# Chunk-inverse doubling in the mixing phase: evacuation of the transposed inverse from PSUM moves from VectorE to ScalarE

A Trainium2 kernel in raw Bass, reviewed for correctness before it was run.

## The reference

~~~python
import jax, jax.numpy as jnp
from jax import lax
import numpy as np
D_MODEL = 1024
BATCH = 1
SEQ = 512
DEPTH = 1
N_META = 16
HEAD_DIM = 64
SB_HEADS = D_MODEL // (2 * HEAD_DIM)
RW_HEADS = D_MODEL // (2 * HEAD_DIM)
SB_WIDTH = SB_HEADS * HEAD_DIM
RW_WIDTH = RW_HEADS * HEAD_DIM
DECAY_LORA = 64
AAA_LORA = 64
GATE_LORA = 128
RW_SHIFT_WIDTH = 3 * RW_WIDTH + DECAY_LORA + AAA_LORA + GATE_LORA
P_IN = 3 * SB_WIDTH + RW_SHIFT_WIDTH + 2 * D_MODEL
D_FF = -(-8 * D_MODEL // (3 * 256)) * 256
Q_BLOCK = 128
RMS_EPS = 1e-6
GN_EPS = 64e-5
kernel_name = 'hybrid_stickbreak_rwkv7_block'
def rms_norm(x, g):
    xf = x.astype(jnp.float32)
    y = xf * lax.rsqrt(jnp.mean(xf * xf, axis=-1, keepdims=True) + RMS_EPS)
    return (y * g.astype(jnp.float32)).astype(x.dtype)
def token_shift(p, mu):
    prev = jnp.pad(p, ((0, 0), (1, 0), (0, 0)))[:, :-1]
    return p + mu * (prev - p)
def sb_block(q_blk, q_pos, k, v):
    T = k.shape[2]
    z = jnp.einsum('bhqd,bhsd->bhqs', q_blk, k).astype(jnp.float32) * (HEAD_DIM ** -0.5)
    visible = jnp.arange(T)[None, :] < q_pos[:, None]
    neg_log_1m_beta = jnp.where(visible, jax.nn.softplus(z), 0.0)
    between = lax.cumsum(neg_log_1m_beta, axis=3, reverse=True) - neg_log_1m_beta
    weights = jnp.where(visible, jnp.exp(jax.nn.log_sigmoid(z) - between), 0.0)
    return jnp.einsum('bhqs,bhsd->bhqd', weights.astype(v.dtype), v)
def stick_breaking_attention(q, k, v):
    B, T, _ = q.shape
    S = T - N_META
    nb = S // Q_BLOCK
    to_heads = lambda t: t.reshape(B, T, SB_HEADS, HEAD_DIM).transpose(0, 2, 1, 3)
    q, k, v = to_heads(q), to_heads(k), to_heads(v)
    lead = sb_block(q[:, :, :N_META], jnp.arange(N_META), k, v)
    qb = q[:, :, N_META:].reshape(B, SB_HEADS, nb, Q_BLOCK, HEAD_DIM).transpose(2, 0, 1, 3, 4)
    starts = N_META + Q_BLOCK * jnp.arange(nb)
    body = lambda args: sb_block(args[0], args[1] + jnp.arange(Q_BLOCK), k, v)
    out = lax.map(body, (qb, starts))
    out = out.transpose(1, 2, 0, 3, 4).reshape(B, SB_HEADS, S, HEAD_DIM)
    o = jnp.concatenate([lead, out], axis=2)
    return o.transpose(0, 2, 1, 3).reshape(B, T, SB_WIDTH)
def rwkv7_scan(r, decay, k, v, kk, a):
    B, T, H, N = r.shape
    def step(S, inp):
        r_t, w_t, k_t, v_t, kk_t, a_t = inp
        sa = jnp.einsum('bhvk,bhk->bhv', S, -kk_t)
        S = (S * w_t[:, :, None, :] + sa[..., None] * (kk_t * a_t)[:, :, None, :]
             + v_t[..., None] * k_t[:, :, None, :])
        y = jnp.einsum('bhvk,bhk->bhv', S, r_t)
        return S, y
    xs = tuple(jnp.moveaxis(t, 1, 0) for t in (r, decay, k, v, kk, a))
    S0 = jnp.zeros((B, H, N, N), jnp.float32)
    _, ys = lax.scan(step, S0, xs)
    return jnp.moveaxis(ys, 0, 1)
def rwkv7_time_mix(r, k, v, xw, xa, xg, decay_up, decay_base, aaa_up, aaa_base, gate_up,
                   k_k, k_a, r_k, ln_gain, ln_bias):
    B, T, _ = r.shape
    f32 = jnp.float32
    heads = lambda t: t.astype(f32).reshape(B, T, RW_HEADS, HEAD_DIM)
    w_log = -jax.nn.softplus(-(decay_base + jnp.tanh(xw) @ decay_up)) - 0.5
    decay = jnp.exp(-jnp.exp(w_log.astype(f32)))
    a = jax.nn.sigmoid(aaa_base + xa @ aaa_up)
    g = jax.nn.sigmoid(xg) @ gate_up
    kk = heads(k * k_k)
    kk = kk / jnp.maximum(jnp.sqrt(jnp.sum(kk * kk, axis=-1, keepdims=True)), 1e-12)
    k = k * (1.0 + (a - 1.0) * k_a)
    rh, kh, vh, ah = heads(r), heads(k), heads(v), heads(a)
    y = rwkv7_scan(rh, heads(decay), kh, vh, kk, ah)
    mu = jnp.mean(y, axis=-1, keepdims=True)
    var = jnp.mean(jnp.square(y - mu), axis=-1, keepdims=True)
    y = ((y - mu) * lax.rsqrt(var + GN_EPS)).reshape(B, T, RW_WIDTH)
    y = y * ln_gain.astype(f32) + ln_bias.astype(f32)
    bonus = jnp.sum(rh * kh * r_k.astype(f32), axis=-1, keepdims=True) * vh
    y = (y + bonus.reshape(B, T, RW_WIDTH)) * g.astype(f32)
    return y.astype(r.dtype)
def setup_inputs(seed: int = 0) -> dict:
    key = jax.random.key(seed)
    ks = jax.random.split(key, 26)
    nrm = lambda k, shape, s: jax.random.normal(k, shape, jnp.float32) * s
    L = DEPTH
    return {
        'x': nrm(ks[0], (BATCH, SEQ, D_MODEL), 1.0),
        'meta_tokens': nrm(ks[1], (N_META, D_MODEL), 1.0),
        'norm_mix_pre': 1.0 + nrm(ks[2], (L, D_MODEL), 0.05),
        'norm_mix_post': 1.0 + nrm(ks[3], (L, D_MODEL), 0.05),
        'w_in': nrm(ks[4], (L, D_MODEL, P_IN), D_MODEL ** -0.5),
        'rw_shift_mu': jax.random.uniform(ks[5], (L, RW_SHIFT_WIDTH), jnp.float32),
        'rw_decay_up': nrm(ks[6], (L, DECAY_LORA, RW_WIDTH), 0.5 * DECAY_LORA ** -0.5),
        'rw_decay_base': jax.random.uniform(ks[7], (L, RW_WIDTH), jnp.float32, -6.0, -1.0),
        'rw_aaa_up': nrm(ks[8], (L, AAA_LORA, RW_WIDTH), AAA_LORA ** -0.5),
        'rw_aaa_base': nrm(ks[9], (L, RW_WIDTH), 0.1),
        'rw_gate_up': nrm(ks[10], (L, GATE_LORA, RW_WIDTH), GATE_LORA ** -0.5),
        'rw_k_k': 0.85 + nrm(ks[11], (L, RW_WIDTH), 0.1),
        'rw_k_a': 1.0 + nrm(ks[12], (L, RW_WIDTH), 0.1),
        'rw_r_k': nrm(ks[13], (L, RW_HEADS, HEAD_DIM), 0.1),
        'rw_ln_gain': 1.0 + nrm(ks[14], (L, RW_WIDTH), 0.05),
        'rw_ln_bias': nrm(ks[15], (L, RW_WIDTH), 0.02),
        'w_branch_sb': nrm(ks[16], (L, SB_WIDTH, D_MODEL), SB_WIDTH ** -0.5),
        'w_branch_rw': nrm(ks[17], (L, RW_WIDTH, D_MODEL), RW_WIDTH ** -0.5),
        'w_out': nrm(ks[18], (L, D_MODEL, D_MODEL), D_MODEL ** -0.5),
        'norm_ffn_pre': 1.0 + nrm(ks[19], (L, D_MODEL), 0.05),
        'norm_ffn_post': 1.0 + nrm(ks[20], (L, D_MODEL), 0.05),
        'w_ffn_gate': nrm(ks[21], (L, D_MODEL, D_FF), D_MODEL ** -0.5),
        'w_ffn_up': nrm(ks[22], (L, D_MODEL, D_FF), D_MODEL ** -0.5),
        'w_ffn_down': nrm(ks[23], (L, D_FF, D_MODEL), D_FF ** -0.5),
    }
def reference(x, meta_tokens, norm_mix_pre, norm_mix_post, w_in, rw_shift_mu, rw_decay_up,
              rw_decay_base, rw_aaa_up, rw_aaa_base, rw_gate_up, rw_k_k, rw_k_a, rw_r_k,
              rw_ln_gain, rw_ln_bias, w_branch_sb, w_branch_rw, w_out, norm_ffn_pre,
              norm_ffn_post, w_ffn_gate, w_ffn_up, w_ffn_down):
    B = x.shape[0]
    meta = jnp.broadcast_to(meta_tokens[None].astype(x.dtype), (B, N_META, D_MODEL))
    h = jnp.concatenate([meta, x], axis=1)
    cut = [3 * SB_WIDTH, 3 * SB_WIDTH + RW_SHIFT_WIDTH, 3 * SB_WIDTH + RW_SHIFT_WIDTH + D_MODEL]
    rw_cut = [RW_WIDTH, 2 * RW_WIDTH, 3 * RW_WIDTH, 3 * RW_WIDTH + DECAY_LORA,
              3 * RW_WIDTH + DECAY_LORA + AAA_LORA]
    for l in range(DEPTH):
        u = rms_norm(h, norm_mix_pre[l]) @ w_in[l]
        u_sb, u_rw, gate_sb, gate_rw = jnp.split(u, cut, axis=-1)
        sq, sk, sv = jnp.split(u_sb, 3, axis=-1)
        o_sb = stick_breaking_attention(sq, sk, sv)
        u_rw = token_shift(u_rw, rw_shift_mu[l])
        rr, rk, rv, rxw, rxa, rxg = jnp.split(u_rw, rw_cut, axis=-1)
        o_rw = rwkv7_time_mix(rr, rk, rv, rxw, rxa, rxg, rw_decay_up[l], rw_decay_base[l],
                              rw_aaa_up[l], rw_aaa_base[l], rw_gate_up[l], rw_k_k[l], rw_k_a[l],
                              rw_r_k[l], rw_ln_gain[l], rw_ln_bias[l])
        merged = (jax.nn.sigmoid(gate_sb) * (o_sb @ w_branch_sb[l])
                  + jax.nn.sigmoid(gate_rw) * (o_rw @ w_branch_rw[l]))
        h = h + rms_norm(merged @ w_out[l], norm_mix_post[l])
        f = rms_norm(h, norm_ffn_pre[l])
        f = (jax.nn.silu(f @ w_ffn_gate[l]) * (f @ w_ffn_up[l])) @ w_ffn_down[l]
        h = h + rms_norm(f, norm_ffn_post[l])
    return h[:, N_META:]
_drawn_inputs = setup_inputs
def setup_inputs(seed=0):
    import zlib
    import numpy as np
    out = dict(_drawn_inputs(seed))
    spreads = {}
    factors = {'rw_decay_up': 5.002, 'rw_aaa_base': 2.815, 'rw_ln_bias': 5.548}
    for name, (base, spread) in spreads.items():
        noise = np.random.default_rng([zlib.crc32(name.encode()), seed]).standard_normal(out[name].shape)
        drawn = base * np.exp(spread * noise) if base else spread * noise
        out[name] = __import__('jax').numpy.asarray(drawn.astype(out[name].dtype))
    for name, factor in factors.items():
        out[name] = (out[name] * factor).astype(out[name].dtype)
    return out
~~~

## The kernel before

This version passed the check below.

Parts that the change does not touch are left out, as marked.

~~~python
from contextlib import ExitStack
import concourse.bass as bass
from concourse import mybir
F32 = mybir.dt.float32
F32R = mybir.dt.float32r
U8 = mybir.dt.uint8
ALU = mybir.AluOpType
ACT = mybir.ActivationFunctionType
P = 128
D = 1024
SEQ = 512
META = 16
T = META + SEQ
HALF = T // 2
KT = D // P
HD = 64
PAIRS = 4
C = 64
PAD = C - META
NC_ = 1 + SEQ // C
TP = NC_ * C
LEVELS = 6
DFF = 2816
FT = DFF // P
QB = SEQ // P
RMS_EPS = 1e-6
GN_EPS = 64e-5
DEC = 0.6065306597126334
BIG_Z = 40.0
N_ZERO = 9
HIDDEN = -1e30
SQ, SK, SV, RR, RK, RV, XWA, XG, GSB, GRW = 0, 4, 8, 12, 16, 20, 24, 25, 26, 34
V_MU, V_DB, V_AB, V_KK, V_KA, V_RK, V_LG, V_LB = 0, 14, 18, 22, 26, 30, 34, 38
NVEC = 42
K_ID, K_TRI, K_CTRI, K_BLK, K_BDS, K_LE, K_RST = 0, 128, 256, 384, 512, 640, 704
NK = K_RST + T
NB = LEVELS * P
RAW = 4
SPL = 2
BLOCKS = (4, 0, 1, 2, 3)
ORDER = [("xwa", XWA, 0), ("xg", XG, 0)]
for _p in range(PAIRS):
    ORDER += [("r", RR + _p, _p), ("k", RK + _p, _p), ("v", RV + _p, _p), ("sk", SK + _p, _p)]
ORDER += [("sv", SV + _p, _p) for _p in range(PAIRS)] + [("sq", SQ + _p, _p) for _p in range(PAIRS)]
N_IN = len(ORDER)
AHEAD = 3
MERGE = []
for _j in range(KT + AHEAD):
    if _j >= AHEAD:
        MERGE += [("branch", _j - AHEAD)]
    if _j < KT:
        MERGE += [("gate_sb", _j), ("gate_rw", _j)]
U_MIX = N_IN
U_OUT = U_MIX + 3 * KT
U_FFN = U_OUT + KT
U_DOWN = U_FFN + 2 * FT
N_UNITS = U_DOWN + FT
N_FFN_LOOP = 2 * FT // RAW
assert U_FFN % SPL == 0 and 2 * FT % RAW == 0 and RAW % SPL == 0
PREP_PE = ["decay", "aaa", "norm", "bonus"]
PREP_ACT = ["sig", "aaa", "ksq", "inc", "inv", "exc", "rnorm"]
PREP_DVE = ["csum", "csum_x", "max", "recip", "kk", "kkn", "a", "bneg", "b", "k_a", "kmod", "rk", "bonus"]
PREP_POOL = ["chunk", "r", "k"]
INV_ITEMS = {"B": ([], [], [], ["b0", "b1"]),
             "A": (["A"], [], ["aab", "xt0", "arb"], ["ixt"]),
             **{f"W{_j}": ([f"W{_j}"], [f"w{_j}"], [], []) for _j in range(1, LEVELS)},
             **{f"Y{_j}": ([f"Y{_j}"], [], [f"xt{_j}"], []) for _j in range(1, LEVELS)},
             **{f"R{_j}": ([f"R{_j}"], [], [f"x{_j}"], []) for _j in range(LEVELS - 1)}}
SEQ_ITEMS = {"K": ([], [], [], ["k0", "k1", "a0", "a1", "kh", "bh"]),
             "F": (["F", "T0"], ["bh0", "bh1"], ["aak", "ark"], []),
             "T": (["T1", "T2"], ["kh0", "kh1"], ["v0", "v1"], []),
             "Z": (["Z"], ["z"], [], []),
             "SA": (["SA"], ["sa"], ["decay"], []),
             "S": (["OUT", "S"], ["out"], ["s"], [])}
ATT_ITEMS = {**{f"Q{_j}": ([f"Q{_j}"], [f"z{_j}"], [], [f"m{_j}"] if _j < 4 else []) for _j in range(5)},
             "M": ([], [], ["min1", "min0"], []),
             "E1": ([], ["exp1"], [], []), "E0": ([], ["exp0"], [], []),
             "L1": ([], ["ln1"], ["max1"], []), "L0": ([], ["ln0"], ["max0"], []),
             "H1": ([], [], ["hi1", "lo1"], []), "H0": ([], [], ["hi0", "lo0"], []),
             **{f"C{_j}": ([f"C{_j}"], [], [f"s{_j}"], []) for _j in range(5)},
             "V1": ([], ["w1"], [], []), "V0": ([], ["w0", "wm"], [], []),
             "O": (["O"], ["o"], [], [])}
ITEMS = {"inv": INV_ITEMS, "seq": SEQ_ITEMS, "att": ATT_ITEMS}
POST_PE = ["mean0", "mean1", "var0", "var1", "gate0", "gate1"]
POST_ACT = ["sq0", "sq1", "sqrt0", "sqrt1", "hi0", "hi1"]
POST_DVE = ["centre0", "centre1", "var0", "recip0", "var1", "recip1"] + \
           [f"{s}{i}" for i in range(2) for s in ("norm", "gain", "bonus", "out", "lo")]
TAIL_1 = [f"{s}{b}" for b in range(QB) for s in ("ms", "rec")] + \
         [f"{s}{b}" for b in range(QB) for s in ("z", "res")] + \
         [f"{s}{b}" for b in range(QB) for s in ("ms_f", "rec_f")] + [f"xn{b}" for b in range(QB)]
TAIL_FFN = ["silu", "act", "hi", "lo"]
TAIL_2 = [f"{s}{b}" for b in range(QB) for s in ("ms", "rec")] + \
         [f"{s}{b}" for b in range(QB) for s in ("z", "res")]
FFN_AT = len(TAIL_1)
LAST_AT = FFN_AT + FT * len(TAIL_FFN)
def after(steps, n, step):
    return n * len(steps) + steps.index(step) + 1
def mixing_order():
    heads = 2 * PAIRS
    att = [("att", 0, f"Q{j}") for j in range(5)]
    for h in range(heads):
        for s in ("M", "E1", "O-", "E0", "L1", "L0", "H1", "Q0", "H0", "C3", "Q1", "C2", "Q2", "C1", "Q3", "V1", "C0", "Q4", "C4", "V0"):
            if s == "O-":
                att += [("att", h - 1, "O")] if h else []
            elif s[0] == "Q":
                att += [("att", h + 1, s)] if h + 1 < heads else []
            else:
                att += [("att", h, s)]
    att += [("att", heads - 1, "O")]
    inverse = ["A", "R0"] + [f"{s}{j}" for j in range(1, LEVELS) for s in ("W", "Y", "R")][:-1]
    half = len(inverse) // 2
    rounds = half * (NC_ - 1) + len(inverse) + 2
    order = [("inv", 0, "B")]
    taken = 0
    for r in range(rounds):
        seq = []
        for c in range(NC_):
# ... lines 118 to 120 left out
            if c and r == half * c - 2:
                seq.append(("inv", c, "B"))
        lots = [[("inv", c, inverse[r - half * c]) for c in range(e, NC_, 2) if 0 <= r - half * c < len(inverse)]
                for e in range(2)] + [seq]
        for i, lot in enumerate(lots):
# ... lines 126 to 130 left out
MIXING = mixing_order()
MIX_PE, MIX_ACT, MIX_DVE, MIX_POOL = (
# ... lines 133 to 135 left out
def build(nc, x, meta, w_in, w_sb, w_rw, w_out, w_g, w_u, w_d, decay_up, aaa_up, gate_up,
          vecs, g_mix_pre, g_mix_post, g_ffn_pre, g_ffn_post, kf, kb, out):
    with ExitStack() as ctx:
        def sem(name):
            return ctx.enter_context(nc.semaphore(name))
# ... lines 141 to 143 left out
        def sb(name, shape, dt=F32):
            size = 1
            for n in shape[1:]:
                size *= n
            size *= 1 if dt == U8 else 4
            t = nc.alloc_sbuf_tensor_at(name, shape, dt, offset=cursor[0])
            cursor[0] += (size + 31) // 32 * 32
# ... lines 151 to 229 left out
        NS = 1280 + SEQ
# ... lines 231 to 270 left out
        psum = ctx.enter_context(nc.psum_tensor("psum", [P, 8, 512], F32))
# ... lines 272 to 275 left out
        def halves(ap):
            return ap.rearrange("p (a b) -> p a b", a=2)
        def quads(b, n):
            return psum[:, b, 0:PAIRS * n].rearrange("p (q n) -> p q n", q=PAIRS)
        ident_in = sem("ident_in")
# ... lines 281 to 351 left out
        def hi_unit(act, u):
            act.wait_ge(w_in_raw[u % RAW], landed(u))
            if u >= SPL:
                act.wait_ge(w_used, u - SPL + 1)
            nc.scalar.activation(w_hi[u % SPL][:], raw[u % RAW][:], ACT.Copy).then_inc(w_hi_done, 1)
        def lo_unit(dve, u):
            dve.wait_ge(w_hi_done, u + 1)
# ... lines 359 to 371 left out
        WIDTH = [SEQ - P * j for j in range(QB)] + [SEQ]
        OFF = [sum(WIDTH[:j]) for j in range(QB + 1)]
        KEYS = [(META + P * j, P) for j in range(QB)] + [(0, META)]
        PART = (slice(0, NS // 2), slice(NS // 2, NS))
        I0, I1 = (0, 2), (1, 3)
        S0, S1 = 4, 5
        CBANK, QBANK = 6, 7
# ... lines 379 to 383 left out
        def _(sp):
# ... lines 385 to 393 left out
            for dst, src in ((masks_f[:], kb), (consts[:, K_TRI:NK], kf[:, K_TRI:NK]), (lora[0:64, :], decay_up),
                             (lora[64:P, :], aaa_up), (gup[:], gate_up)):
                sp.dma_start(dst, src).then_inc(const_in, 16)
            for u in range(2, U_FFN):
                if u == U_OUT + RAW:
# ... lines 399 to 402 left out
                if u == U_MIX + 1:
                    sp.wait_ge(mix_pe, len(MIX_PE))
                load_unit(sp, u)
            with sp.Fori(0, N_FFN_LOOP) as i:
# ... lines 407 to 421 left out
        def _(pool):
# ... lines 423 to 430 left out
            for p in range(PAIRS):
# ... lines 432 to 434 left out
                pool.wait_ge(prep_dve, after(PREP_DVE, p, "kmod"))
                pool.wait_ge(prep_act, after(PREP_ACT, p, "inv"))
                g.tensor_tensor(kt[:, p, PAD:TP], kmod[:], p_inv[:], ALU.mult).then_inc(prep_pool, 1)
            pool.wait_ge(prep_pool, PAIRS * len(PREP_POOL))
# ... lines 439 to 449 left out
            for kind, n, item in MIXING:
# ... lines 451 to 455 left out
                if (kind, item) == ("inv", "B"):
                    if c:
                        pool.wait_ge(mix_pe, upto(MIX_PE, "inv", c - 1, "A"))
                    for i in range(2):
                        g.tensor_copy(top(b_bd, i), bt[i * C:(i + 1) * C, :, cols(c)]).then_inc(mix_pool, 1)
                if (kind, item) == ("inv", "A"):
                    if c >= 3:
                        pool.wait_ge(mix_pe, upto(MIX_PE, "seq", c - 3, "SA"))
                    g.tensor_copy(xt_bd[c % 3][:], ident.unsqueeze(1).to_broadcast([P, PAIRS, P])).then_inc(mix_pool, 1)
                if (kind, item) == ("seq", "K"):
                    pcb = pc[:, :, c:c + 1].to_broadcast([P, PAIRS, C])
                    if c:
                        pool.wait_ge(mix_pe, upto(MIX_PE, "seq", c - 1, "Z"))
                    for src, dst in ((kt, k_bd), (ar[:, 0], a_bd)):
                        for i in range(2):
                            g.tensor_copy(top(dst, i), src[i * C:(i + 1) * C, :, cols(c)]).then_inc(mix_pool, 1)
                    pool.wait_ge(mix_pool, upto(MIX_POOL, "seq", c, "a1"))
                    g.tensor_tensor(kt[:, :, cols(c)], kt[:, :, cols(c)], pcb, ALU.mult).then_inc(mix_pool, 1)
                    g.tensor_tensor(bt[:, :, cols(c)], bt[:, :, cols(c)], pcb, ALU.mult).then_inc(mix_pool, 1)
                if kind == "att" and item[0] == "Q" and item != "Q4":
                    j = int(item[1])
                    pool.wait_ge(mix_act, upto(MIX_ACT, "att", h, f"z{j}"))
                    d = zs[h % 2][:, OFF[j]:OFF[j] + P]
                    g.affine_select(out=d, in_=d, compare_op=ALU.is_gt, fill=HIDDEN, base=0,
# ... lines 480 to 488 left out
        LATE = late_items()
# ... lines 490 to 497 left out
        def _(act):
            s_ = nc.scalar
            def norm_hi(n, width, c0):
                for h in range(2):
                    act.wait_ge(n_tp, n + h + 1)
                    s_.activation(h_hi[:, 4 * h:4 * h + 4, c0:c0 + width], quads((n + h) % 4, width),
                                  ACT.Copy).then_inc(n_hi, 1)
            def square(i):
                b = BLOCKS[i]
                n = META if b == 4 else P
                act.wait_ge(x_in[b], 16)
                s_.activation(xn[b][0:n, :], xb[b][0:n, :], ACT.Square,
# ... lines 510 to 525 left out
            act.wait_ge(vec_tp, 1)
            s_.activation(vcol[:, 0:NVEC], psum[:, 7, 0:NVEC], ACT.Copy).then_inc(vec_ok, 1)
            hi_unit(act, 1)
            n_shift = 0
            for u, (kind, f, p) in enumerate(ORDER):
# ... lines 531 to 534 left out
                if kind in ("xwa", "xg", "r", "k", "v"):
                    if n_shift >= 3:
                        act.wait_ge(shifted, n_shift - 2)
                    s_.activation(halves(stage[n_shift % 3][:, 1:T + 1]), ps, ACT.Copy).then_inc(in_out, 1)
                    n_shift += 1
                elif kind == "sk":
                    s_.activation(halves(kT[:, p, :]), ps, ACT.Copy).then_inc(in_out, 1)
                elif kind == "sv":
                    if p >= 2:
                        act.wait_ge(v_tp, p - 1)
                    s_.activation(halves(vst[p % 2][:]), ps, ACT.Copy).then_inc(in_out, 1)
                else:
                    s_.activation(qT[:, p, :], bank(2 * (u % 2)), ACT.Copy, scale=HD ** -0.5).then_inc(in_out, 1)
                if u + 2 != U_MIX + 1:
                    hi_unit(act, u + 2)
# ... lines 550 to 559 left out
                    if q:
                        act.wait_ge(prep_dve, after(PREP_DVE, q - 1, "kmod"))
                    s_.activation(halves(sig_w[:]), both(4), ACT.Sigmoid,
                                  bias=vcol[:, V_DB + q:V_DB + q + 1]).then_inc(prep_act, 1)
                    act.wait_ge(prep_pe, after(PREP_PE, q, "aaa"))
                    s_.activation(halves(a_gate[:]), both(6), ACT.Sigmoid,
                                  bias=vcol[:, V_AB + q:V_AB + q + 1]).then_inc(prep_act, 1)
                    act.wait_ge(shifted, 2 + 3 * q + 2)
                    s_.activation(ksq[:], kp[q % 2][:], ACT.Square,
                                  scale=vcol[:, V_KK + q:V_KK + q + 1]).then_inc(prep_act, 1)
                if q in range(PAIRS) and step == 1:
                    if q:
                        act.wait_ge(prep_pool, after(PREP_POOL, q - 1, "k"))
                    act.wait_ge(prep_dve, after(PREP_DVE, q, "csum"))
                    s_.activation(p_inc[:], csum[:], ACT.Exp, scale=-DEC).then_inc(prep_act, 1)
                    s_.activation(p_inv[:], csum[:], ACT.Exp, scale=DEC).then_inc(prep_act, 1)
                    act.wait_ge(prep_dve, after(PREP_DVE, q, "csum_x"))
                    s_.activation(p_exc[:], csum_x[:], ACT.Exp, scale=-DEC).then_inc(prep_act, 1)
                if q in range(PAIRS) and step == 2:
                    act.wait_ge(prep_dve, after(PREP_DVE, q, "recip"))
                    s_.activation(rnorm[:], rnorm[:], ACT.Sqrt).then_inc(prep_act, 1)
                if 19 <= u < 23:
                    act.wait_ge(v_tp, u - 18)
                    o = u - 19
                    s_.activation(vtok[:, :, P * o:P * o + P], quads(4, P), ACT.Copy).then_inc(v_out, 1)
                    s_.activation(vmeta[:, P * o:P * o + P], psum[0:META, 5, 0:P], ACT.Copy).then_inc(v_out, 1)
            act.wait_ge(mix_zero, N_ZERO)
            for kind, n, s in MIXING:
                c = h = n
                e = c % 2
                if kind == "inv" and s[0] == "W":
                    act.wait_ge(mix_pe, upto(MIX_PE, "inv", c, s))
                    s_.activation(w_bd[e][:], quads(I0[e], P), ACT.Copy).then_inc(mix_act, 1)
                if kind == "seq":
                    for name, it, bnk, dst in (("T0", "F", S1, bh_bd), ("T1", "T", S0, kh_bd)):
                        if s == it:
                            act.wait_ge(mix_pe, upto(MIX_PE, "seq", c, name))
                            for i in range(2):
                                s_.activation(top(dst, i), quads(bnk, P)[0:C, :, i * C:(i + 1) * C],
                                              ACT.Copy).then_inc(mix_act, 1)
                    for name, bnk, dst in (("Z", S0, z_bd), ("SA", S1, sa_bd)):
                        if s == name:
                            act.wait_ge(mix_pe, upto(MIX_PE, "seq", c, name))
                            s_.activation(dst[:], quads(bnk, P), ACT.Copy).then_inc(mix_act, 1)
                    if s == "S":
                        act.wait_ge(mix_pe, upto(MIX_PE, "seq", c, "OUT"))
                        s_.activation(ar[:, 0, :, cols(c)], quads(S0, C), ACT.Copy).then_inc(mix_act, 1)
                if kind == "att":
                    hp, hr = h // 2, h % 2
                    z_h = zs[h % 2]
                    if s[0] == "Q":
                        j = int(s[1])
                        rows = META if j == 4 else P
                        act.wait_ge(mix_pe, upto(MIX_PE, "att", h, s))
                        s_.activation(z_h[0:rows, OFF[j]:OFF[j] + WIDTH[j]], psum[0:rows, QBANK, 0:WIDTH[j]],
                                      ACT.Copy).then_inc(mix_act, 1)
                    if s[0] == "E":
                        act.wait_ge(mix_dve, upto(MIX_DVE, "att", h, f"min{s[1]}"))
                        part = sp_[:, PART[int(s[1])]]
                        s_.activation(part, part, ACT.Exp).then_inc(mix_act, 1)
                    if s[0] == "L":
                        act.wait_ge(mix_act, upto(MIX_ACT, "att", h, f"exp{s[1]}"))
                        part = sp_[:, PART[int(s[1])]]
                        s_.activation(part, part, ACT.Ln, bias=1.0).then_inc(mix_act, 1)
                    if s == "V1":
                        act.wait_ge(mix_dve, upto(MIX_DVE, "att", h, "s2"))
                        w = z_h[:, OFF[2]:OFF[4]]
                        s_.activation(w, w, ACT.Exp).then_inc(mix_act, 1)
                    if s == "V0":
                        act.wait_ge(mix_dve, upto(MIX_DVE, "att", h, "s0"))
                        w = z_h[:, 0:OFF[2]]
                        s_.activation(w, w, ACT.Exp).then_inc(mix_act, 1)
                        act.wait_ge(mix_dve, upto(MIX_DVE, "att", h, "s4"))
                        w = z_h[0:META, OFF[4]:NS]
                        s_.activation(w, w, ACT.Exp).then_inc(mix_act, 1)
                    if s == "O":
                        act.wait_ge(mix_pe, upto(MIX_PE, "att", h, "O"))
                        s_.activation(qT[hr * HD:(hr + 1) * HD, hp, :], psum[hr * HD:(hr + 1) * HD, QBANK, :],
                                      ACT.Copy).then_inc(mix_act, 1)
            for kind, i in LATE:
                if kind == "osb":
                    act.wait_ge(mix_act, len(MIX_ACT))
                    act.wait_ge(mix_pool, len(MIX_POOL))
                    act.wait_ge(mix_pe, len(MIX_PE))
                    hi_unit(act, U_MIX + 1)
                    s_.activation(osb_hi[:], qT[:], ACT.Copy).then_inc(osb_h, 1)
                if kind == "mean":
                    for q in range(2):
                        act.wait_ge(post_dve, after(POST_DVE, i, f"centre{q}"))
                        s_.activation(ysq[q][:], y_of(2 * i + q), ACT.Square).then_inc(post_act, 1)
                if kind == "gate":
# ... lines 651 to 653 left out
                    for q in range(2):
                        act.wait_ge(post_dve, after(POST_DVE, i, f"out{q}"))
                        s_.activation(orw_hi[:, 2 * i + q, :], yo[q][:], ACT.Copy).then_inc(post_act, 1)
                if kind == "unit":
                    u = U_MIX + i
                    what, j = MERGE[i]
                    act.wait_ge(w_used, u + 1)
                    if what == "branch":
                        hi_unit(act, u + 2)
                        act.wait_ge(mrg_dve, 4 * j + 3)
                        s_.activation(mg_hi[:, j, :], mrg_t[0][:], ACT.Copy).then_inc(mrg_hi, 1)
                    else:
                        n = gate_no(i)
                        if j >= AHEAD:
# ... lines 668 to 690 left out
            with act.Fori(0, N_FFN_LOOP) as i:
                for s in range(RAW):
# ... lines 693 to 699 left out
                    act.wait_ge(w_in_raw[v % RAW], i * 16 + landed(v))
                    s_.activation(w_hi[v % SPL][:], raw[v % RAW][:], ACT.Copy).then_inc(w_hi_done, 1)
            for k in range(2, FT):
                hi_unit(act, U_DOWN + k)
# ... lines 704 to 709 left out
        def _(dve):
# ... lines 711 to 745 left out
            for u, (kind, f, p) in enumerate(ORDER):
                if kind in ("xwa", "xg", "r", "k", "v"):
                    st = stage[n_shift % 3]
                    dst = {"xwa": twx[:], "xg": sg[:], "r": rp[p % 2][:], "k": kp[p % 2][:],
                           "v": vv[:, p, PAD:TP]}[kind]
                    dve.wait_ge(in_out, u + 1)
# ... lines 752 to 757 left out
                    mu = V_MU + f - RR
                    v_.scalar_tensor_tensor(dst, diff[:], vcol[:, mu:mu + 1], st[:, 1:T + 1],
                                            ALU.mult, ALU.add).then_inc(shifted, 1)
                    n_shift += 1
# ... lines 762 to 797 left out
                if q in range(PAIRS) and step == 3:
                    dve.wait_ge(prep_pe, after(PREP_PE, q, "bonus"))
                    m = HALF - META
                    v_.tensor_mul(bonus[:, q, 0:m], psum[:, 6, META:HALF], vv[:, q, C:C + m])
                    v_.tensor_mul(bonus[:, q, m:SEQ], psum[:, 7, 0:HALF], vv[:, q, C + m:TP]).then_inc(prep_dve, 1)
            dve.wait_ge(mix_zero, N_ZERO)
            dve.wait_ge(w_split, U_MIX + 1)
            v_.tensor_copy(tri_r[:], consts[:, K_TRI:K_TRI + 2 * P]).then_inc(tri_ok, 1)
            def pairs_of(ap):
                return ap.unsqueeze(1).to_broadcast([P, PAIRS, ap.shape[1]])
            def twice(ap):
                return ap.unsqueeze(2).to_broadcast([P, PAIRS, 2, C])
            def bd4(ap):
                return ap.rearrange("p q (h n) -> p q h n", h=2)
            def mask4(ap):
                return ap.rearrange("p (h n) -> p h n", h=2).unsqueeze(1).to_broadcast([P, PAIRS, 2, C])
            for kind, n, s in MIXING:
                c = h = n
                e = c % 2
                if kind == "inv" and s == "A":
                    dve.wait_ge(mix_pe, upto(MIX_PE, "inv", c, "A"))
                    ab, rb = quads(I0[e], P)[:, :, 0:C], quads(I0[e], P)[:, :, C:P]
                    v_.tensor_tensor(bd4(aab_bd[e]), twice(ab), mask4(bd_strict), ALU.mult).then_inc(mix_dve, 1)
                    dve.wait_ge(mix_pool, upto(MIX_POOL, "inv", c, "ixt"))
                    v_.copy_predicated(bd4(xt_bd[c % 3]), mask4(bytes_[:, 0:P]), twice(ab)).then_inc(mix_dve, 1)
                    v_.tensor_tensor(arb[c % 3][:], rb, pairs_of(st_le), ALU.mult).then_inc(mix_dve, 1)
                if kind == "inv" and s[0] == "Y":
                    dve.wait_ge(mix_pe, upto(MIX_PE, "inv", c, s))
                    m = int(s[1]) * P
                    v_.copy_predicated(xt_bd[c % 3][:], pairs_of(bytes_[:, m:m + P]), quads(I1[e], P)).then_inc(mix_dve, 1)
                if kind == "inv" and s[0] == "R":
                    dve.wait_ge(mix_pe, upto(MIX_PE, "inv", c, s))
                    v_.tensor_copy(x_bd[e][:], quads(I1[e], P)).then_inc(mix_dve, 1)
                if kind == "seq" and s == "F":
                    dve.wait_ge(mix_pe, upto(MIX_PE, "seq", c, "F"))
                    ak, rk = quads(S0, P)[:, :, 0:C], quads(S0, P)[:, :, C:P]
                    v_.tensor_tensor(bd4(aak_bd), twice(ak), mask4(bd_strict), ALU.mult).then_inc(mix_dve, 1)
                    v_.tensor_tensor(ark[:], rk, pairs_of(st_le), ALU.mult).then_inc(mix_dve, 1)
                if kind == "seq" and s == "T":
                    dve.wait_ge(mix_pe, upto(MIX_PE, "seq", c, "T2"))
                    for i in range(2):
                        v_.tensor_copy(top(v_bd, i), quads(S1, P)[0:C, :, i * C:(i + 1) * C]).then_inc(mix_dve, 1)
                if kind == "seq" and s == "SA":
                    dve.wait_ge(mix_pe, upto(MIX_PE, "seq", c, "SA"))
                    pcb = pc[:, :, c:c + 1].to_broadcast([P, PAIRS, P])
                    v_.tensor_tensor(z_bd[:], s_bd[:], pcb, ALU.mult).then_inc(mix_dve, 1)
                if kind == "seq" and s == "S":
                    dve.wait_ge(mix_pe, upto(MIX_PE, "seq", c, "S"))
                    dve.wait_ge(mix_dve, upto(MIX_DVE, "seq", c, "decay"))
                    v_.tensor_tensor(s_bd[:], quads(S1, P), z_bd[:], ALU.add).then_inc(mix_dve, 1)
                if kind == "att" and s == "M":
                    dve.wait_ge(mix_act, upto(MIX_ACT, "att", h, "z4"))
                    dve.wait_ge(mix_pool, upto(MIX_POOL, "att", h, "m3"))
                    if h:
                        dve.wait_ge(mix_pe, upto(MIX_PE, "att", h - 1, "C4"))
                    for i in (1, 0):
                        v_.tensor_scalar(sp_[:, PART[i]], zs[h % 2][:, PART[i]], BIG_Z, None,
                                         ALU.min).then_inc(mix_dve, 1)
                if kind == "att" and s[0] == "L":
                    dve.wait_ge(mix_act, upto(MIX_ACT, "att", h, f"ln{s[1]}"))
                    part = PART[int(s[1])]
                    v_.tensor_tensor(sp_[:, part], sp_[:, part], zs[h % 2][:, part], ALU.max).then_inc(mix_dve, 1)
                if kind == "att" and s[0] == "H":
                    part = PART[int(s[1])]
                    dve.wait_ge(mix_dve, upto(MIX_DVE, "att", h, f"max{s[1]}"))
                    v_.tensor_copy(sp_hi[:, part], sp_[:, part]).then_inc(mix_dve, 1)
                    dve.wait_ge(mix_dve, upto(MIX_DVE, "att", h, f"hi{s[1]}"))
                    v_.tensor_sub(sp_lo[:, part], sp_[:, part], sp_hi[:, part].bitcast(F32)).then_inc(mix_dve, 1)
                if kind == "att" and s[0] == "C":
                    j = int(s[1])
                    rows = META if j == 4 else P
                    dve.wait_ge(mix_pe, upto(MIX_PE, "att", h, s))
                    d = zs[h % 2][0:rows, OFF[j]:OFF[j] + WIDTH[j]]
                    v_.tensor_tensor(d, d, psum[0:rows, CBANK, SEQ - WIDTH[j]:SEQ],
# ... lines 872 to 980 left out
        def _(pe):
# ... lines 982 to 999 left out
            for u, (kind, f, p) in enumerate(ORDER):
# ... lines 1001 to 1004 left out
                if kind == "sq":
                    outs = [(bank(b), (META, T))]
                else:
                    outs = [(bank(b, HALF), (0, HALF)), (bank(b + 1, HALF), (HALF, T))]
                products(u, 0, outs, h_hi, h_lo, range(KT)).then_inc(w_used, 1)
# ... lines 1010 to 1037 left out
                if 19 <= u < 23:
                    o = u - 19
                    pe.wait_ge(in_out, u)
                    if o == 0:
                        pe.wait_ge(prep_dve, after(PREP_DVE, PAIRS - 1, "max"))
                    else:
                        pe.wait_ge(v_out, 2 * o)
                    for b4 in range(QB):
                        t_.transpose(quads(4, P)[:, b4, :], vst[o % 2][:, META + P * b4:META + P * b4 + P], ident)
                    t_.transpose(psum[0:META, 5, 0:P], vst[o % 2][:, 0:META], ident).then_inc(v_tp, 1)
            pe.wait_ge(in_out, N_IN)
            pe.wait_ge(v_out, 2 * PAIRS)
            pe.wait_ge(prep_dve, PAIRS * len(PREP_DVE))
            pe.wait_ge(mix_zero, N_ZERO)
            def pairs(outs, terms):
                for p in range(PAIRS):
                    for i, (w, m) in enumerate(terms):
                        mm = t_.matmul(outs[:, p, :], w(p), m(p), start=(i == 0), stop=(i == len(terms) - 1))
                return mm
            def whole(t):
                return lambda p: t[:, p, :]
            LAST = LEVELS - 1
            pe.wait_ge(tri_ok, 1)
            for kind, n, s in MIXING:
                c = h = n
                e = c % 2
                at_c = lambda t: lambda p: t[:, p, cols(c)]
                a_and_r = lambda p: ar[:, :, p, cols(c)]
                if kind == "inv" and s == "A":
                    pe.wait_ge(mix_pool, upto(MIX_POOL, "inv", c, "b1"))
                    if c >= 2:
                        pe.wait_ge(mix_act, upto(MIX_ACT, "inv", c - 2, f"w{LAST}"))
                    pairs(quads(I0[e], P), [(whole(b_bd), a_and_r)]).then_inc(mix_pe, 1)
                if kind == "inv" and s[0] == "R":
                    pe.wait_ge(mix_dve, upto(MIX_DVE, "inv", c, f"xt{s[1]}"))
                    for p in range(PAIRS):
                        mm = t_.transpose(quads(I1[e], P)[:, p, :], xt_bd[c % 3][:, p, :], ident)
                    mm.then_inc(mix_pe, 1)
                if kind == "inv" and s[0] == "W":
                    j = int(s[1])
                    pe.wait_ge(mix_dve, upto(MIX_DVE, "inv", c, f"x{j - 1}"))
                    pairs(quads(I0[e], P), [(whole(aab_bd[e]), whole(x_bd[e]))]).then_inc(mix_pe, 1)
                if kind == "inv" and s[0] == "Y":
                    pe.wait_ge(mix_act, upto(MIX_ACT, "inv", c, f"w{s[1]}"))
                    pairs(quads(I1[e], P), [(whole(w_bd[e]), whole(xt_bd[c % 3]))]).then_inc(mix_pe, 1)
                if kind == "seq" and s in ("F", "T"):
                    if s == "F":
                        pe.wait_ge(mix_pool, upto(MIX_POOL, "seq", c, "k1"))
                        if c:
                            pe.wait_ge(mix_act, upto(MIX_ACT, "seq", c - 1, "out"))
                        pairs(quads(S0, P), [(whole(k_bd), a_and_r)]).then_inc(mix_pe, 1)
                        pe.wait_ge(mix_pool, upto(MIX_POOL, "seq", c, "bh"))
                        if c:
                            pe.wait_ge(mix_dve, upto(MIX_DVE, "seq", c - 1, "s"))
                        turns = ((bt, S1),)
                    else:
                        pe.wait_ge(mix_dve, upto(MIX_DVE, "seq", c, "ark"))
                        turns = ((kt, S0), (vv, S1))
                    for src, bnk in turns:
                        if src is vv:
                            pe.wait_ge(mix_act, upto(MIX_ACT, "seq", c, "bh1"))
                        for p in range(PAIRS):
                            mm = t_.transpose(quads(bnk, P)[0:C, p, :], src[:, p, cols(c)], ident)
                        mm.then_inc(mix_pe, 1)
                if kind == "seq" and s == "Z":
                    pe.wait_ge(mix_act, upto(MIX_ACT, "seq", c, "kh1"))
                    pe.wait_ge(mix_dve, upto(MIX_DVE, "seq", c, "v1"))
                    pairs(quads(S0, P), [(whole(a_bd), whole(s_bd)), (whole(aak_bd), whole(v_bd))]).then_inc(mix_pe, 1)
                if kind == "seq" and s == "SA":
                    pe.wait_ge(mix_act, upto(MIX_ACT, "seq", c, "z"))
                    pe.wait_ge(mix_dve, upto(MIX_DVE, "inv", c, f"xt{LAST}"))
                    pairs(quads(S1, P), [(whole(xt_bd[c % 3]), whole(z_bd))]).then_inc(mix_pe, 1)
                if kind == "seq" and s == "S":
                    pe.wait_ge(mix_act, upto(MIX_ACT, "seq", c, "sa"))
                    r_c = lambda p: ar[:, 1, p, cols(c)]
                    pairs(quads(S0, C), [(whole(s_bd), r_c), (whole(v_bd), whole(ark)),
                                         (whole(sa_bd), whole(arb[c % 3]))]).then_inc(mix_pe, 1)
                    pairs(quads(S1, P), [(whole(bh_bd), whole(sa_bd)), (whole(kh_bd), whole(v_bd))]).then_inc(mix_pe, 1)
                if kind == "att":
                    hp, hr = h // 2, h % 2
                    rows = slice(hr * HD, (hr + 1) * HD)
                    if s[0] == "Q":
                        j = int(s[1])
                        k0, kn = KEYS[j]
                        if j:
                            pe.wait_ge(mix_act, upto(MIX_ACT, "att", h, f"z{j - 1}"))
                        elif h >= 2:
                            pe.wait_ge(mix_act, upto(MIX_ACT, "att", h - 2, "o"))
                        elif h:
                            pe.wait_ge(mix_act, upto(MIX_ACT, "att", 0, "z4"))
                        t_.matmul(psum[0:kn, QBANK, 0:WIDTH[j]], kT[rows, hp, k0:k0 + kn],
                                  qT[rows, hp, SEQ - WIDTH[j]:SEQ], start=True, stop=True).then_inc(mix_pe, 1)
                    if s[0] == "C":
# ... lines 1131 to 1136 left out
                        if j == 3:
                            pe.wait_ge(mix_dve, upto(MIX_DVE, "att", h, "lo1"))
                        else:
                            i = 0 if j == 4 else j + 1
                            pe.wait_ge(mix_dve, upto(MIX_DVE, "att", h, f"s{i}"))
                            ones_times(P, P, P, i, False, False)
                        kn = KEYS[j][1]
                        ones_times(kn, kn, 0, j, j == 3, j == 4).then_inc(mix_pe, 1)
                    if s == "O":
                        ps = psum[rows, QBANK, :]
                        z_h = zs[h % 2]
                        pe.wait_ge(mix_act, upto(MIX_ACT, "att", h, "wm"))
                        vc = slice(h * HD, (h + 1) * HD)
                        t_.matmul(ps, vmeta[:, vc], z_h[0:META, OFF[4]:NS], start=True, stop=False)
# ... lines 1151 to 1154 left out
            for kind, i in LATE:
                if kind == "osb":
                    pe.wait_ge(mix_act, len(MIX_ACT))
                    pe.wait_ge(mix_dve, len(MIX_DVE))
                if kind == "mean":
                    for q in range(2):
# ... lines 1161 to 1238 left out
def kernel(**inputs):
# ... lines 1240 to 1255 left out
    args = [nc.dram_tensor(f"in_{n}", v.shape, mybir.dt.from_np(v.dtype), kind="ExternalInput").ap()
            for n, v in arrays.items()]
    out = nc.dram_tensor("out", (SEQ, D), F32, kind="ExternalOutput").ap()
# ... lines 1259 to 1262 left out
~~~

## The change

The mixing phase builds each chunk's triangular inverse level by level: transpose the inverse so far (R), multiply (W), multiply again (Y), and merge under a mask. The change takes the R evacuation into `x_bd` off VectorE, which also carries the masks, the predicated merges and the attention elementwise work, and gives it to ScalarE beside the W evacuation. The item table, the ScalarE and VectorE branches and the TensorE wait before W move together, so `upto` recomputes every semaphore target.

~~~diff
--- before.py
+++ after.py
@@ -64,9 +64,9 @@
 INV_ITEMS = {"B": ([], [], [], ["b0", "b1"]),
              "A": (["A"], [], ["aab", "xt0", "arb"], ["ixt"]),
              **{f"W{_j}": ([f"W{_j}"], [f"w{_j}"], [], []) for _j in range(1, LEVELS)},
              **{f"Y{_j}": ([f"Y{_j}"], [], [f"xt{_j}"], []) for _j in range(1, LEVELS)},
-             **{f"R{_j}": ([f"R{_j}"], [], [f"x{_j}"], []) for _j in range(LEVELS - 1)}}
+             **{f"R{_j}": ([f"R{_j}"], [f"x{_j}"], [], []) for _j in range(LEVELS - 1)}}
 SEQ_ITEMS = {"K": ([], [], [], ["k0", "k1", "a0", "a1", "kh", "bh"]),
              "F": (["F", "T0"], ["bh0", "bh1"], ["aak", "ark"], []),
              "T": (["T1", "T2"], ["kh0", "kh1"], ["v0", "v1"], []),
              "Z": (["Z"], ["z"], [], []),
@@ -586,11 +586,12 @@
             act.wait_ge(mix_zero, N_ZERO)
             for kind, n, s in MIXING:
                 c = h = n
                 e = c % 2
-                if kind == "inv" and s[0] == "W":
+                if kind == "inv" and s[0] in "RW":
                     act.wait_ge(mix_pe, upto(MIX_PE, "inv", c, s))
-                    s_.activation(w_bd[e][:], quads(I0[e], P), ACT.Copy).then_inc(mix_act, 1)
+                    dst, bnk = (x_bd[e], I1[e]) if s[0] == "R" else (w_bd[e], I0[e])
+                    s_.activation(dst[:], quads(bnk, P), ACT.Copy).then_inc(mix_act, 1)
                 if kind == "seq":
                     for name, it, bnk, dst in (("T0", "F", S1, bh_bd), ("T1", "T", S0, kh_bd)):
                         if s == it:
                             act.wait_ge(mix_pe, upto(MIX_PE, "seq", c, name))
@@ -824,11 +825,8 @@
                 if kind == "inv" and s[0] == "Y":
                     dve.wait_ge(mix_pe, upto(MIX_PE, "inv", c, s))
                     m = int(s[1]) * P
                     v_.copy_predicated(xt_bd[c % 3][:], pairs_of(bytes_[:, m:m + P]), quads(I1[e], P)).then_inc(mix_dve, 1)
-                if kind == "inv" and s[0] == "R":
-                    dve.wait_ge(mix_pe, upto(MIX_PE, "inv", c, s))
-                    v_.tensor_copy(x_bd[e][:], quads(I1[e], P)).then_inc(mix_dve, 1)
                 if kind == "seq" and s == "F":
                     dve.wait_ge(mix_pe, upto(MIX_PE, "seq", c, "F"))
                     ak, rk = quads(S0, P)[:, :, 0:C], quads(S0, P)[:, :, C:P]
                     v_.tensor_tensor(bd4(aak_bd), twice(ak), mask4(bd_strict), ALU.mult).then_inc(mix_dve, 1)
@@ -1074,9 +1072,9 @@
                         mm = t_.transpose(quads(I1[e], P)[:, p, :], xt_bd[c % 3][:, p, :], ident)
                     mm.then_inc(mix_pe, 1)
                 if kind == "inv" and s[0] == "W":
                     j = int(s[1])
-                    pe.wait_ge(mix_dve, upto(MIX_DVE, "inv", c, f"x{j - 1}"))
+                    pe.wait_ge(mix_act, upto(MIX_ACT, "inv", c, f"x{j - 1}"))
                     pairs(quads(I0[e], P), [(whole(aab_bd[e]), whole(x_bd[e]))]).then_inc(mix_pe, 1)
                 if kind == "inv" and s[0] == "Y":
                     pe.wait_ge(mix_act, upto(MIX_ACT, "inv", c, f"w{s[1]}"))
                     pairs(quads(I1[e], P), [(whole(w_bd[e]), whole(xt_bd[c % 3]))]).then_inc(mix_pe, 1)
~~~

## The check

The check is the build for the chip, then a run in the instruction-level simulator with its race detector on. The run must end, and the outputs must be finite and agree with the reference within bounds. The ways it can end:

A. it passes
B. a data race: two accesses to the same memory (SBUF, PSUM or DRAM) that nothing orders, a PSUM bank conflict among them
C. a semaphore race: a wait that different increments can meet, or an increment or clear that is not ordered with a wait and can change what the wait sees
D. deadlock or hang: instructions wait on each other for ever, whether the build finds the cycle, the simulator stops, or the run times out
E. NaN or inf turns up in an output or on the way
F. wrong values: finite, but they differ from the reference by more than the check allows
G. a read of memory that was never written or still holds another tile's data, or an access out of bounds
H. the build refuses the kernel: no space, an operand or instruction that the hardware rules do not allow, or a check of the builder such as low-precision accumulation
I. the chip stops the program with an error

## The review, before the run

**Counts.** Each R item now has one ScalarE name (`x{j}`), one `then_inc(mix_act, 1)` and no VectorE name or increment. `s[0] in "RW"` under `kind == "inv"` matches only R and W items. Targets come from the tables through `upto`, so later waits move consistently.

**Deadlock.** W{j} waits for `x{j-1}`, an item from an earlier round. ScalarE's R waits for TensorE's R of the same item. No visible wait points forward in MIXING, so no cycle appears.

**x_bd[e].** ScalarE writes it after `mix_pe` R{j}. The previous reader, W{j} or W5 of chunk c-2, is earlier in TensorE's stream. W waits for the new write. Safe. Before R0 TensorE has waited for `prep_dve`, `in_out`, `v_out` and `mix_zero`, so earlier use of that memory is covered too.

**Bank I1[e].** R{j} writes, ScalarE reads, W{j+1} waits for `x{j}`, and Y{j+1} follows on TensorE. Y{j} writes, VectorE merges, and R{j} waits for `xt{j}`. Safe.

**w_bd, aab_bd, xt_bd.** `aab` precedes `xt0`, which R0 waits for. `xt_bd` merges wait for Y. Safe.

**S0, S1, CBANK, QBANK.** Their visible orderings use `ark`, `v1`, `s`, `lo1`, `s{i}` and ScalarE ticks. None uses `x{j}`.

**Operands and numerics.** The copy has the same 512-column shape as the W copy, with a PSUM source and an SBUF destination. It is a plain Copy with no arithmetic change.

**Bank I0[e] deserves the least trust.** Item A has TensorE write `quads(I0[e], P)`. VectorE then reads that bank three times, in the order `"aab", "xt0", "arb"`. The last read is `v_.tensor_tensor(arb[c % 3][:], rb, ...)`, with `rb` being columns C:P of each quad.

The next write of the bank is W1: `pairs(quads(I0[e], P), [(whole(aab_bd[e]), whole(x_bd[e]))])`.

For chunk 0 the VectorE ticks are aab=1, xt0=2, arb=3 and, before the change, x0=4. R0 waits only for `xt0`, so `mix_dve >= 2`. W1 used to wait for `x0`, so `mix_dve >= 4`; this also proved that `arb` had finished reading.

Now W1 waits for `x0` on `mix_act`. That chain is xt0 → TensorE R0 → ScalarE x0 → W1. It never passes through tick 3. Nothing in it orders VectorE's `arb` read of bank 0 before TensorE's overwrite of all 512 columns.

Can another TensorE wait cover it? `inverse` has 16 steps and `half` is 8, so chunk c does A, R0, W1 in rounds 8c, 8c+1, 8c+2.
- Odd c: chunk c-1 is in the even lot, which comes first. Its R3 in round 8c+2 waits for `xt3`, from round 8c+1, after `arb` of c in VectorE order. Covered by luck.
- Even c: W1 comes before the odd lot's R3, so that cover is missing.
- c = 0: no earlier chunk exists. The attention list starts Q0..Q4, whose TensorE waits are on ScalarE `z` ticks, and ScalarE's z copies wait only on TensorE. About 160 attention items over 82 rounds of three lots gives roughly four by then, all Q. The first VectorE wait in attention is C3 on `lo1`, much later.

So at least chunk 0 has an unordered PSUM read and write in bank 0. In time `arb` (256 columns per partition) would probably finish during the R0 transposes and the 512-column ScalarE copy, so values may well be right. An ordering-based detector flags it regardless. The Trainium skill's page "PSUM — Partial Sum Buffer" says the hardware does not arbitrate such a pair: it raises a collision error, and the colliding read mostly returns wrong data.

The repair is for W1 also to wait for `arb` on `mix_dve`, or for `arb` to precede `xt0`.

Chances: A 9, B 85, C 1, D 1, E 0.5, F 2, G 0.5, H 0.5, I 0.5.

Forecast: B

## The result

The version failed with a data race.

~~~text
PsumBankConflict: PSUM bank conflict (core 0): PE WRITE(psum) and the earlier DVE READ(psum) both use PSUM bank 0, partitions 0-31, and nothing orders them: the earlier instruction is DVE instruction #142 and engine PE is only synchronized with DVE instructions through #141. Two engines may not access one 2048-byte PSUM bank within the same 32-partition quadrant at the same time, reads included and whether or not their bytes overlap (here partitions 0-127 on DVE and 0-127 on PE): the bank is one single-ported RAM per partition and the hardware does not arbitrate. On trn2 the NEFF runs to completion and NRT reports TRAINIUM_NC_ERROR_TYPE_PSUM_COLLISION (NRT_EXEC_COMPLETED_WITH_ERR, code 1004), a colliding read can return corrupted data and a colliding Activation or DVE write is mostly dropped; measured for every pairing of a PE write, an Activation read or write and a DVE read or write in one block, clean across quadrants and across banks. Order the two with a semaphore wait, or put them on different banks. (neuron-cc's scheduler fences such pairs, in a pass concourse does not run; Tile serializes the accesses to each PSUM bank.)
Prior Instruction I-2185 : DVE TensorTensor out=[dt.float32@arb0_117_set:[[256, 128], [1, 256]]] in=[dt.float32@psum_set+64:[[4096, 128], [128, 4], [1, 64]], dt.float32@consts_57_set+640:[[1232, 128], [0, 4], [1, 64]]] op=AluOpType.mult  update:S[mix_dve]++1
Current Instruction I-4426 :  PE Matmult wait:S[mix_act]>=2 out=[dt.float32@psum_set:[[4096, 128], [1, 128]]] in=[dt.float32@x_bd0_120_set:[[512, 128], [1, 128]], dt.float32@aab_bd0_139_set:[[512, 128], [1, 128]]] start_tensor_calc=True stop_tensor_calc=True tile_size=(128, 128) tile_position=(0, 0) 
~~~

## The repair

A later version passed the same check. Against the failing version:

~~~diff
--- before.py
+++ after.py
@@ -1068,18 +1068,20 @@
                     pairs(quads(I0[e], P), [(whole(b_bd), a_and_r)]).then_inc(mix_pe, 1)
                 if kind == "inv" and s[0] == "R":
                     pe.wait_ge(mix_dve, upto(MIX_DVE, "inv", c, f"xt{s[1]}"))
                     for p in range(PAIRS):
                         mm = t_.transpose(quads(I1[e], P)[:, p, :], xt_bd[c % 3][:, p, :], ident)
                     mm.then_inc(mix_pe, 1)
                 if kind == "inv" and s[0] == "W":
                     j = int(s[1])
                     pe.wait_ge(mix_act, upto(MIX_ACT, "inv", c, f"x{j - 1}"))
+                    if j == 1:
+                        pe.wait_ge(mix_dve, upto(MIX_DVE, "inv", c, "arb"))
                     pairs(quads(I0[e], P), [(whole(aab_bd[e]), whole(x_bd[e]))]).then_inc(mix_pe, 1)
                 if kind == "inv" and s[0] == "Y":
                     pe.wait_ge(mix_act, upto(MIX_ACT, "inv", c, f"w{s[1]}"))
                     pairs(quads(I1[e], P), [(whole(w_bd[e]), whole(xt_bd[c % 3]))]).then_inc(mix_pe, 1)
                 if kind == "seq" and s in ("F", "T"):
                     if s == "F":
                         pe.wait_ge(mix_pool, upto(MIX_POOL, "seq", c, "k1"))
                         if c:
                             pe.wait_ge(mix_act, upto(MIX_ACT, "seq", c - 1, "out"))
~~~

## Why

**The fault.** Item A of chunk c fills bank `I0[e]` from TensorE, and VectorE then reads that bank three times, ticking `mix_dve` in the table's order `["aab", "xt0", "arb"]`. The third read is `v_.tensor_tensor(arb[c % 3][:], rb, pairs_of(st_le), ALU.mult)`, where `rb` is columns C to P of each quad. The bank's next writer is W1, `pairs(quads(I0[e], P), [(whole(aab_bd[e]), whole(x_bd[e]))])`.

Before the change, W1 waited on `mix_dve` for `x0`. VectorE made `x0` after `arb` in its own stream, so the tick that released W1 also proved that `arb` had finished with the bank. No printed line states that second duty.

The change makes W1 wait with `pe.wait_ge(mix_act, upto(MIX_ACT, "inv", c, f"x{j - 1}"))`. What VectorE must have done by then is what that chain carries. W1 waits for ScalarE's `x0`, which waits for TensorE's R0, and R0 waits for `xt0`, one tick before `arb`. The data in `x_bd` is correctly ordered, but the read of the bank is not.

**The message.** The earlier access writes `arb0` from `psum_set+64` with pattern `[128, 4], [1, 64]`. That is columns 64 to 127 of each quad in bank 0. The later one is a matmul on `x_bd0` and `aab_bd0`, writing 128 columns from the start of the bank and waiting for `mix_act` to reach 2.

Tick 2 fixes the item. ScalarE makes `x0`, `w1` and `x1` in that order, so no `x1` can be earlier than tick 3, and later chunks come later still. The matmul is therefore the first one of W1 for chunk 0.

TensorE is synchronised with VectorE through #141 and the read is #142, which is the gap of one between `xt0` and `arb`. For pair 0 the bytes overlap as well: the write covers columns 0 to 127 and the read covers 64 to 127.

**The repair.** The two added lines do all of it: `if j == 1:` and `pe.wait_ge(mix_dve, upto(MIX_DVE, "inv", c, "arb"))`. They make TensorE wait for completion of the read before it writes the bank, for every chunk. This is a cure, because the missing order now exists. W2 to W5 follow W1 in TensorE's stream and need no wait of their own. The added wait points backwards, since `arb` belongs to item A, two steps before W1. The transfer of the R copy to ScalarE remains as the change made it.

**Not settled.** The tool stopped at chunk 0. The left-out lines of `mixing_order` decide which later chunks were ordered by other TensorE waits on VectorE. Whether the failing version's values would have been right was not run.

## On a chip

It could do harm whenever the two accesses overlap in time: the skill page on PSUM and the tool message both say that a PE write and a VectorE read of one bank and quadrant raise a collision error, and that the colliding read can return wrong data. Here the matmul also overwrites columns that `arb` reads. Whether they would overlap in time on a chip was not run.

## The review in hindsight

The review forecast the right letter and named the pair the tool reported. The deciding step was to go past the buffer that moved, `x_bd`, and ask what else the old wait on `mix_dve` had proved. Listing `"aab", "xt0", "arb"` against R0's wait for `xt0` gave the gap of exactly one tick, and the message shows it as #142 against #141.

The check on odd chunks, through R3's wait for `xt3`, was useful because it shows how cover by chance differs from chunk to chunk. It and the count of about four early attention items rest on how the lots are emitted, in lines left out, and the run confirms neither. On cover, the run shows that nothing ordered the pair for chunk 0. The remark that `arb` would probably finish in time is an estimate with no run behind it.

## What to carry to other kernels

When an operation moves to another engine, list everything its old semaphore tick proved, including earlier instructions in the old engine's stream that finished before it. For each PSUM bank, find the last reader on each engine before the next writer and check that the writer's waits reach that reader's tick and not merely the tick before it. A correct wait for the data operand does not by itself show that other readers of the output bank have finished.
